# RMSNorm, gated delta-rule and short-convolution mixer, output projection, final norm

A Trainium2 kernel in Tile, and a series of changes to it. Each change is traced through the code, then its result is given.

For each half of the sequence a prologue normalises tiles of tokens, transposes them on TensorE and splits them into high and low float32r parts. The input projection then runs as a list of jobs, eight per head (k, q, v, c, h, b, sz, z), each over three column groups with 24 matmuls per group. Python generators (`prologue`, `gates`, `delta_blocks`, `delta_scan`) are interleaved with these jobs by `pump`, which follows the estimated clocks `clk` and `dve`; deferred Vector work waits in the queue `side`, which is emptied in order. `manual_schedule` lists PE, Activation, DVE and Pool, so these engines keep the order in which the code emits their instructions, while the `nc.sync` transfers are not listed. Tiles of one tag share `bufs` slots, Tile orders accesses to them, and the `done` keys keep the emission order consistent before the output projection, residual and final norm.

## The inputs

The reference program's inputs, by name, type and shape:

~~~text
x: float32 [1, 2048, 1024]
meta_tokens: float32 [16, 1024]
norm_g: float32 [1, 1024]
w_in: float32 [1, 1024, 8208]
dn_conv_w: float32 [1, 4, 3072]
dn_A_log: float32 [1, 8]
dn_dt_bias: float32 [1, 8]
dn_out_g: float32 [1, 128]
sc_conv_w: float32 [1, 3, 1024]
w_out: float32 [1, 2048, 1024]
final_g: float32 [1024]
~~~

## The kernel

This version passes the check below. Parts that the changes do not touch are left out, as marked.

~~~python
from collections import deque
from contextlib import ExitStack
import concourse.bass as bass
import concourse.tile as tile
from concourse import mybir
from concourse.masks import make_identity
from concourse._compat import with_exitstack
F32 = mybir.dt.float32
F32R = mybir.dt.float32r
AF = mybir.ActivationFunctionType
ALU = mybir.AluOpType
AX = mybir.AxisListType
PSUM = bass.MemoryType.PSUM
BF16 = mybir.dt.bfloat16
D = 1024
SEQ = 2048
NM = 16
NH = 8
HD = 128
KT = D // 128
HALF = 1024
NC = HALF // 128
EPS = 1e-6
NEG = -1e30
# ... lines 25 to 40 left out
):
# ... lines 42 to 50 left out
    ysd = tc.dram_tile([SEQ // 128, 128, 512], F32, name="ysd")
    ctx.enter_context(
        tc.manual_schedule(
            engines={
                mybir.EngineType.PE,
                mybir.EngineType.Activation,
                mybir.EngineType.DVE,
                mybir.EngineType.Pool,
            }
        )
    )
    clk = [0.0]
    dve = [0.0]
    streams = []
    side = deque()
    timed = []
    done = set()
    LAG = 0.7
    def V(cost):
        dve[0] = max(dve[0], clk[0]) + cost
    def start(gen):
        streams.append([gen, clk[0]])
    def pump():
        for st in list(streams):
            if st[1] <= clk[0]:
                try:
                    st[1] = clk[0] + next(st[0])
                except StopIteration:
                    streams.remove(st)
        while side and dve[0] < clk[0] + LAG:
            fn, cost = side.popleft()
            V(cost)
            fn()
        while timed and timed[0][0] <= clk[0]:
            timed.pop(0)[1]()
    def when_done(fn):
        timed.append((max(dve[0], clk[0]) + 0.3, fn))
    def require(*keys):
        while not all(k in done for k in keys):
            clk[0] += 0.2
            pump()
    def side_until(key):
        while key not in done:
            fn, cost = side.popleft()
            V(cost)
            fn()
    def later(fn, cost, key=None):
        def f():
            fn()
            if key is not None:
                done.add(key)
        side.append((f, cost))
    def mmr(out_, n, **kw):
        nc.tensor.matmul(out_, **kw)
        clk[0] += max(n / 2400.0, 0.107)
    def mmf(out_, cost=0.218, **kw):
        nc.tensor.matmul(out_, start=kw.pop("start", True), stop=kw.pop("stop", True), **kw)
        clk[0] += cost
    def tr(out_, in_, n=128):
        nc.tensor.transpose(out=out_, in_=in_, identity=ident[:n, :n])
        clk[0] += 0.109
    cp = ctx.enter_context(tc.tile_pool(name="cp", bufs=1))
    pmm = ctx.enter_context(tc.tile_pool(name="pmm", bufs=3, space=PSUM))
    pta = ctx.enter_context(tc.tile_pool(name="pta", bufs=2, space=PSUM))
    prec = ctx.enter_context(tc.tile_pool(name="prec", bufs=2, space=PSUM))
    po = ctx.enter_context(tc.tile_pool(name="po", bufs=1, space=PSUM))
    def ptile(pool, tag, shape):
        return pool.tile(shape, F32, tag=tag, name=tag)
    ident = cp.tile([128, 128], F32, tag="ident", name="ident")
    make_identity(nc, ident)
    nhalf = cp.tile([128, 8], F32, tag="nhalf", name="nhalf")
    nc.gpsimd.memset(nhalf, -0.5)
    def power(y, a, n, np_=128):
        nc.gpsimd.tensor_tensor(out=y, in0=a, in1=nhalf[:np_, :n], op=ALU.pow)
    def newton(dst, a, y, t):
        nc.vector.tensor_tensor(out=t, in0=y, in1=y, op=ALU.mult)
        nc.vector.scalar_tensor_tensor(t, t, -0.5, a, op0=ALU.mult, op1=ALU.mult)
        nc.vector.scalar_tensor_tensor(dst, t, 1.5, y, op0=ALU.add, op1=ALU.mult)
        V(0.21)
    ph1 = ExitStack()
    hp = ph1.enter_context(tc.tile_pool(name="hp", bufs=1, side="left", reuse_waits="tile"))
    wp = ph1.enter_context(tc.tile_pool(name="wp", bufs=2, side="left", reuse_waits="tile"))
    sp = ph1.enter_context(tc.tile_pool(name="sp", bufs=1, side="left", reuse_waits="tile"))
    phd = ExitStack()
    dp = phd.enter_context(tc.tile_pool(name="dp", bufs=1, side="right", reuse_waits="tile"))
    vp = phd.enter_context(tc.tile_pool(name="vp", bufs=2, side="right", reuse_waits="tile"))
    pp = phd.enter_context(tc.tile_pool(name="pp", bufs=1, side="right", reuse_waits="tile"))
    def vt(pool, shape, tag, **kw):
        return pool.tile(shape, kw.pop("dt", F32), tag=tag, name=tag, **kw)
    prow = vt(sp, [128, 3 + 1040], "raw", bufs=2)[:, :128]
    nc.sync.dma_start(prow[0:96], dn_conv_w[0].rearrange("j (t p) -> (j t) p", p=128))
    nc.sync.dma_start(prow[96:120], sc_conv_w[0].rearrange("j (t p) -> (j t) p", p=128))
# ... lines 143 to 147 left out
    nc.sync.dma_start(pcol[:, 128:129], dn_out_g.rearrange("o p -> p o"))
    def tap(j, t):
        return pcol[:, j * 24 + t : j * 24 + t + 1]
    def stap(j, t):
        return pcol[:, 96 + j * 8 + t : 97 + j * 8 + t]
# ... lines 153 to 157 left out
    W = vt(pp, [128, NC, 128], "W")
    X = vt(pp, [128, NC, 64], "X")
# ... lines 160 to 166 left out
    def constants():
# ... lines 168 to 174 left out
            base=0,
            channel_multiplier=-1,
        )
        nc.gpsimd.memset(qcar, 0.0)
        nc.gpsimd.memset(ucar, 0.0)
        nc.gpsimd.memset(W, 0.0)
        nc.gpsimd.memset(X[0:64], 0.0)
        nc.gpsimd.memset(eyep, 0.0)
        for q in range(4):
            for m in range(8):
                nc.gpsimd.memset(eyep[32 * q : 32 * q + 32, m, 8 * q + m : 8 * q + m + 1], 1.0)
        nc.sync.dma_start(negA, dn_A_log.partition_broadcast(128).rearrange("p o h -> p (o h)"))
        nc.sync.dma_start(dtb, dn_dt_bias.partition_broadcast(128).rearrange("p o h -> p (o h)"))
        nc.scalar.activation(negA, negA, AF.Exp)
        nc.vector.tensor_scalar(negA, negA, -1.0, None, op0=ALU.mult)
        wabr = vt(sp, [128, 3 + 1040], "raw", bufs=2)[:, :128].rearrange("p (k c) -> p k c", c=16)
        nc.sync.dma_start(wabr, win[:, :, 4096:4112])
        nc.scalar.activation(wab[:, :, 0:16], wabr, AF.Copy)
        nc.vector.tensor_tensor(out=wab[:, :, 16:32], in0=wabr, in1=wab[:, :, 0:16], op=ALU.subtract)
    groups = (
        ((0, 400, 0, 3), (400, 384, 3, 3), (784, 256, 6, 2)),
        ((0, 384, 0, 3), (384, 384, 3, 3), (768, 256, 6, 2)),
    )
    NTOK = (1040, 1024)
    Hs = {}
    def prologue(hf):
        m0 = NM if hf == 0 else 0
        hi, lo = {}, {}
        Hs[hf] = (hi, lo)
        tiles = ([(0, NM, 0)] if hf == 0 else []) + [
            (m0 + 128 * c, 128, 0 if c < 3 else 1 if c < 6 else 2) for c in range(NC)
        ]
        xts = {}
        def load(i):
            col, n, g = tiles[i]
            if hf == 0:
                xt = vt(sp, [128, 3 + 1040], f"sc_{'cuy'[i % 3]}")
            else:
                xt = vt(sp, [128, 3 + 1040], "raw", bufs=2)
            xts[i] = xt = xt[:n, :D]
            nc.sync.dma_start(xt, meta_tokens if n == NM else xs[hf * HALF + col - m0 :][:128])
        def norm(i):
            n = tiles[i][1]
            xt = xts[i]
            ms = vt(vp, [128, 1], "ms")[:n]
            if i % 2 == 0:
                nc.scalar.activation(junk[:n], xt, AF.Square, accum_out=ms)
                nc.vector.tensor_scalar(ms, ms, 1.0 / D, EPS, op0=ALU.mult, op1=ALU.add)
            else:
                st = vt(vp, [128, 2, 6], "st")[:n]
                mv = vt(vp, [128, 2], "mv")[:n]
                for j in range(2):
                    nc.vector.bn_stats(out=st[:, j, :], in_=xt[:, 512 * j : 512 * j + 512])
                nc.vector.bn_aggr(out=mv, in_=st)
                nc.vector.scalar_tensor_tensor(
                    ms, mv[:, 0:1], mv[:, 0:1], mv[:, 1:2], op0=ALU.mult, op1=ALU.add
                )
                nc.vector.tensor_scalar(ms, ms, EPS, None, op0=ALU.add)
                V(1.3)
            y, t, rs = (vt(vp, [128, 1], f"px{a}")[:n] for a in "ytr")
            power(y, ms, 1, n)
            newton(rs, ms, y, t)
            nc.vector.tensor_scalar(xt, xt, rs, None, op0=ALU.mult)
            V(0.65)
        def turn(i, kk):
            col, n, g = tiles[i]
            off = col - groups[hf][g][0]
            pt = ptile(pta, "ta", [128, 4, 128])
            for k in range(4):
                kx = kk * 4 + k
                tr(pt[:, k, :n], xts[i][:, kx * 128 : kx * 128 + 128], n)
            for k in range(4):
                kx = kk * 4 + k
                nc.scalar.activation(hi[g][:, kx, off : off + n], pt[:, k, :n], AF.Copy, scale=ngc[kx])
            for k in range(4):
                kx = kk * 4 + k
                h_ = hi[g][:, kx, off : off + n]
                nc.vector.scalar_tensor_tensor(
                    lo[g][:, kx, off : off + n], pt[:, k, :n], ngc[kx], h_, op0=ALU.mult, op1=ALU.subtract
                )
            V(0.8)
        depth = 3 if hf == 0 else 2
        for i in range(depth):
            load(i)
        yield 0.5
        norm(0)
        for i, (col, n, g) in enumerate(tiles):
            yield 0.3
            if i + 1 < len(tiles):
                norm(i + 1)
            if g not in hi:
                while hf and ("free", g) not in done:
                    yield 0.2
                n0 = groups[0][g][1]
                hi[g] = vt(hp, [128, KT, n0], f"hh{g}", dt=F32R)
                lo[g] = vt(hp, [128, KT, n0], f"hl{g}", dt=F32R)
            yield 0.3
            turn(i, 0)
            yield 0.6
            turn(i, 1)
            if i + depth < len(tiles):
                load(i + depth)
            if i + 1 == len(tiles) or tiles[i + 1][2] != g:
                done.add(("h", hf, g))
    G = {}
    def gates(hf):
        m0 = NM if hf == 0 else 0
        nch = 9 if hf == 0 else 8
        Wd = NH * nch
        hi, lo = Hs[hf]
        abT = vt(sp, [128, 3 + 1040], "sc_c")[:32]
        for g, (g0, n, _, _) in enumerate(groups[hf]):
            pm = ptile(pmm, "mm", [128, 512])
            for s, src in enumerate((hi[g], lo[g])):
                for k in range(KT):
                    mmr(
                        pm[:32, :n],
                        n,
                        lhsT=wab[:, k, :],
                        rhs=src[:, k, :n],
                        start=(s == 0 and k == 0),
                        stop=(s == 1 and k == KT - 1),
                    )
            nc.scalar.activation(abT[:, g0 : g0 + n], pm[:32, :n], AF.Copy)
            yield 0.0
        done.add(("ab", hf))
        yield 0.6
        pt = ptile(pta, "ta", [128, 512])
        ab2 = vt(dp, [128, 9, 32], "ab2")
        for c in range(NC):
            tr(pt[:, c * 32 : c * 32 + 32], abT[:, m0 + 128 * c : m0 + 128 * c + 128], 32)
        nc.vector.tensor_copy(ab2[:, 0:8, :].rearrange("p c m -> p (c m)"), pt[:, :256])
        if hf == 0:
            nc.vector.memset(ab2[:, 8, :], 0.0)
            pt = ptile(pta, "ta", [128, 512])
            tr(pt[:NM, :32], abT[:, 0:NM], 32)
            nc.vector.tensor_copy(ab2[:NM, 8, :], pt[:NM, :32])
        yield 0.6
        def sm(tag, lead=()):
            return vt(dp, [128, *lead, NH, nch], tag)
        def hc(lo_):
            return ab2[:, :nch, lo_ : lo_ + 8].rearrange("p c h -> p h c")
# ... lines 317 to 320 left out
        tt(out=a, in0=a, in1=dtb.unsqueeze(2).to_broadcast([128, NH, nch]), op=ALU.add)
        ts(e[:, 0], a, -1.0, None, op0=ALU.mult)
        tt(out=e[:, 0], in0=e[:, 0], in1=a, op=ALU.min)
        ts(e[:, 2], b, 0.0, None, op0=ALU.min)
        ts(e[:, 1], b, -1.0, None, op0=ALU.mult)
        tt(out=e[:, 1], in0=e[:, 1], in1=b, op=ALU.min)
        nc.scalar.activation(e, e, AF.Exp)
        V(1.1)
        yield 2.0
        beta = vt(vp, [128, NH, nch], f"beta{hf}", bufs=1)
        ts(t, e[:, 1], 1.0, None, op0=ALU.add)
        nc.vector.reciprocal(t, t)
        tt(out=beta, in0=t, in1=e[:, 2], op=ALU.mult)
        ts(t, e[:, 0], 2.0, None, op0=ALU.add)
        nc.vector.reciprocal(t, t)
        tt(out=s, in0=t, in1=e[:, 0], op=ALU.mult)
# ... lines 337 to 340 left out
        for d_ in (13, 11, 9, 7, 5, 3):
            tt(out=t, in0=t, in1=s2, op=ALU.mult)
            ts(t, t, 1.0 / d_, None, op0=ALU.add)
            V(0.3)
            yield 0.6
        tt(out=t, in0=t, in1=s2, op=ALU.mult)
        stt(t, t, 1.0, s, op0=ALU.add, op1=ALU.mult)
        ts(a, a, 0.0, None, op0=ALU.max)
        stt(t, t, 2.0, a, op0=ALU.mult, op1=ALU.add)
        tt(out=t, in0=t, in1=negA.unsqueeze(2).to_broadcast([128, NH, nch]), op=ALU.mult)
        V(0.7)
        yield 1.2
        gcum = vt(vp, [128, NH, nch], f"gcum{hf}", bufs=1)
        gf = gcum.rearrange("p h c -> p (h c)")
        pt = ptile(pta, "ta", [128, 512])
        mmf(pt[:, :Wd], lhsT=triu, rhs=t.rearrange("p h c -> p (h c)"))
        nc.vector.tensor_copy(gf, pt[:, :Wd])
        neg = vt(vp, [128, NH, nch], f"neg{hf}", bufs=1)
        nc.scalar.activation(neg, gcum, AF.Exp)
        ts(neg, neg, -1.0, None, op0=ALU.mult)
        yield 1.5
        pt = ptile(pta, "ta", [128, 512])
# ... lines 363 to 366 left out
        G[hf] = dict(beta=beta, gcum=gcum, neg=neg, nch=nch)
        yield 2.0
        done.add(("G", hf))
    class Job:
        def __init__(self, hf, col, init, consume, fin=None, skip=False):
            self.hf, self.col, self.init, self.consume, self.fin, self.skip = (
                hf,
                col,
                init,
                consume,
                fin,
                skip,
            )
            self.begun = False
    jobs = []
    accs = []
    def load_w(j):
        if j < len(jobs):
            J = jobs[j]
            J.wr = vt(wp, [128, KT, 128], "wr")
            nc.sync.dma_start(J.wr, win[:, :, J.col : J.col + 128])
    def split_w(j):
        if j >= len(jobs):
            return
        J = jobs[j]
        J.wh = vt(wp, [128, KT, 128], "wh", dt=F32R)
        J.wl = vt(wp, [128, KT, 128], "wl", dt=F32R)
        nc.scalar.activation(J.wh, J.wr, AF.Copy)
        def half(i):
            s_ = slice(4 * i, 4 * i + 4)
            nc.vector.tensor_tensor(out=J.wl[:, s_], in0=J.wr[:, s_], in1=J.wh[:, s_], op=ALU.subtract)
            if i == 1:
                load_w(j + 2)
        later(lambda: half(0), 0.6)
        later(lambda: half(1), 0.6, ("w", j))
    def run_group(j, g):
        J = jobs[j]
        hf = J.hf
        require(("h", hf, g))
        if not J.begun:
            J.begun = True
            if J.init:
                J.init()
            side_until(("w", j))
        hi, lo = Hs[hf]
        g0, n, c0, ncg = groups[hf][g]
        b = n - 128 * ncg if J.skip else 0
        pm = ptile(pmm, "mm", [128, 512])
        o_ = pm[:, : n - b]
        step = 4 if n > 256 else 6
        q = 0
        for k in range(KT):
            for w_, h_ in ((J.wh, hi), (J.wh, lo), (J.wl, hi)):
                mmr(o_, n - b, lhsT=w_[:, k, :], rhs=h_[g][:, k, b:n], start=(q == 0), stop=(q == 23))
                q += 1
                if q % step == 0 and q < 24:
                    pump()
        J.consume(g, g0, n, c0, ncg, pm)
        pump()
        if g == 2:
            if J.fin:
                J.fin()
            split_w(j + 2)
    def conv_job(hf, s, col, t, pre, emit):
        st = {}
        def init():
            pre()
            st["raw"] = raw = vt(sp, [128, 3 + 1040], "raw", bufs=2)
            nc.gpsimd.tensor_copy(raw[:, 0:3], qcar[:, t, :])
        def consume(g, g0, n, c0, ncg, pm):
            raw = st["raw"]
            nc.scalar.activation(raw[:, 3 + g0 : 3 + g0 + n], pm[:, :n], AF.Copy)
            if len(accs) >= 3:
                require(accs[-3])
            accs.append(("conv", hf, t, g))
            a = vt(vp, [128, 400], "acc", bufs=3)[:, :n]
            nc.scalar.activation(a, pm[:, :n], AF.Copy, scale=tap(3, t))
            def more(j):
                nc.vector.scalar_tensor_tensor(
                    a, raw[:, g0 + j : g0 + j + n], tap(j, t), a, op0=ALU.mult, op1=ALU.add
                )
                if j == 0:
                    when_done(last)
            def last():
                emit(g, g0, n, c0, ncg, a)
                done.add(("conv", hf, t, g))
            c = n / 960.0 + 0.16
            later(lambda: more(2), c)
            later(lambda: more(1), c)
            later(lambda: more(0), c)
        def fin():
            if hf == 0:
                raw = st["raw"]
                nc.scalar.activation(qcar[:, t, :], raw[:, NTOK[0] : NTOK[0] + 3], AF.Copy)
        return Job(hf, col, init, consume, fin)
    slot = {}
    def slot_jobs(hf, s):
        m0 = NM if hf == 0 else 0
        i = hf * NH + s
        d = slot[i] = {}
        def pre_k():
            if i >= 2:
                require(("scan", i - 2))
            d["kq"] = vt(dp, [128, NC, 2, 128], "kq", bufs=2)
            d["km"] = vt(dp, [128, NM], "km", bufs=2) if hf == 0 else None
        def pre_v():
            if i >= 1:
                require(("vr", i - 1))
            d["vT"] = vt(dp, [128, 1040], "vT")
        def to_kq(w):
            def f(g, g0, n, c0, ncg, a):
                mm_ = n - 128 * ncg
                if mm_ and w == 0:
                    nc.scalar.activation(d["km"], a[:, :mm_], AF.Silu)
                nc.scalar.activation(
                    d["kq"][:, c0 : c0 + ncg, w, :], a[:, mm_:].rearrange("p (c j) -> p c j", j=128), AF.Silu
                )
            return f
        def to_v(g, g0, n, c0, ncg, a):
            nc.scalar.activation(d["vT"][:, g0 : g0 + n], a, AF.Silu)
        def pre_z():
            if i >= 1:
                require(("out", i - 1))
            d["zs"] = vt(dp, [128, HALF], "zs")
        def on_gate(g, g0, n, c0, ncg, pm):
            nc.scalar.activation(d["zs"][:, 128 * c0 : 128 * (c0 + ncg)], pm[:, : 128 * ncg], AF.Silu)
        def fin_z():
            done.add(("z", i))
        kj = conv_job(hf, s, D + s * 128, 8 + s, pre_k, to_kq(0))
        qj = conv_job(hf, s, s * 128, s, lambda: None, to_kq(1))
        vj = conv_job(hf, s, 2 * D + s * 128, 16 + s, pre_v, to_v)
        zj = Job(hf, 3 * D + s * 128, pre_z, on_gate, fin_z, skip=True)
        base = 4 * D + 16 + s * 128
        sc = {}
        def pre_c():
            require(("ab", hf))
            sc["c"] = vt(sp, [128, 3 + 1040], "sc_c")
        def pre_h():
            sc["u"] = vt(sp, [128, 3 + 1040], "sc_u")
            sc["y"] = vt(sp, [128, 3 + 1040], "sc_y")
            nc.gpsimd.tensor_copy(sc["u"][:, 0:2], ucar[:, s, :])
        def on_c(g, g0, n, c0, ncg, pm):
            nc.scalar.activation(sc["c"][:, g0 : g0 + n], pm[:, :n], AF.Copy)
        def on_h(g, g0, n, c0, ncg, pm):
            u = sc["u"]
            nc.vector.tensor_tensor(
                out=u[:, 2 + g0 : 2 + g0 + n], in0=pm[:, :n], in1=sc["c"][:, g0 : g0 + n], op=ALU.mult
            )
            V(n / 960.0 + 0.065)
            a = sc["y"][:, g0 : g0 + n]
            def first():
                nc.vector.tensor_scalar(a, u[:, g0 : g0 + n], stap(0, s), None, op0=ALU.mult)
            def more(j):
                nc.vector.scalar_tensor_tensor(
                    a, u[:, g0 + j : g0 + j + n], stap(j, s), a, op0=ALU.mult, op1=ALU.add
                )
            later(first, n / 1920.0 + 0.065)
            later(lambda: more(1), n / 960.0 + 0.065)
            later(lambda: more(2), n / 960.0 + 0.065, ("sc", i, g))
        def fin_h():
            if hf == 0:
                nc.scalar.activation(ucar[:, s, :], sc["u"][:, NTOK[0] : NTOK[0] + 2], AF.Copy)
        def on_b(g, g0, n, c0, ncg, pm):
            side_until(("sc", i, g))
            a = sc["y"][:, g0 + n - 128 * ncg : g0 + n]
            nc.vector.tensor_tensor(out=a, in0=pm[:, : 128 * ncg], in1=a, op=ALU.mult)
            V(0.5)
        def on_sz(g, g0, n, c0, ncg, pm):
            z_ = sc["c"][:, g0 : g0 + 128 * ncg]
            nc.scalar.activation(z_, pm[:, : 128 * ncg], AF.Silu)
            a = sc["y"][:, g0 + n - 128 * ncg : g0 + n]
            def f():
                nc.vector.tensor_tensor(out=a, in0=a, in1=z_, op=ALU.mult)
                t0 = hf * NC + c0
                nc.sync.dma_start(
                    mixd[t0 : t0 + ncg, :, 8 + s, :].rearrange("t p j -> p t j"),
                    a.rearrange("p (t j) -> p t j", j=128),
                )
            later(f, 0.5)
        cj = Job(hf, base + SCW, pre_c, on_c)
        hj = Job(hf, base + 2 * SCW, pre_h, on_h, fin_h)
        bj = Job(hf, base, None, on_b, skip=True)
        szj = Job(hf, base + 3 * SCW, None, on_sz, skip=True)
        return [kj, qj, vj, cj, hj, bj, szj, zj]
    SCW = D
    def substitution(nb, XT, prod, n, ncol):
        nc.vector.tensor_copy(XT[:, :, 0], prod[:, :, 0])
        p_ = nb.shape[0]
        for i in range(1, n):
            nrow = nb[:, 0:i, i].unsqueeze(1).to_broadcast([p_, ncol, i])
            nc.vector.scalar_tensor_tensor(
                prod[:, :, 0:i], nrow, -1.0, XT[:, :, 0:i], op0=ALU.mult, op1=ALU.mult
            )
            yield
            nc.vector.tensor_reduce(out=XT[:, :, i], in_=prod[:, :, 0 : i + 1], axis=AX.X, op=ALU.add)
            yield
# ... lines 563 to 576 left out
    def delta_blocks():
        for i in range(2 * NH):
            hf, hd = divmod(i, NH)
            m0 = NM if hf == 0 else 0
            d = slot[i]
            while not all(("conv", hf, t, 2) in done for t in (hd, 8 + hd)) or ("G", hf) not in done:
                yield 0.3
            g_ = G[hf]
            nch = g_["nch"]
            kq = d["kq"]
            E = vt(dp, [128, NC, 128], "E")
# ... lines 588 to 606 left out
            M = vt(dp, [128, NC, 128], "M")
            P = vt(dp, [128, NC, 128], "P", bufs=2)
            for b4 in range(2):
                cs = slice(4 * b4, 4 * b4 + 4)
                pms = []
                for c2 in range(2):
                    pm = ptile(pta, "ta", [128, 2, 2, 128])
                    pms.append(pm)
                    for c in range(2):
                        kc = kq[:, 4 * b4 + 2 * c2 + c]
# ... lines 617 to 623 left out
                for c2 in range(2):
# ... lines 625 to 636 left out
                    yield 0.5
                nc.vector.tensor_scalar(ssk[:, cs], ssk[:, cs], EPS, None, op0=ALU.add)
                V(0.07)
                power(py, ssk[:, cs], 4)
# ... lines 641 to 672 left out
            if hf == 0:
                yield from meta_inputs(hd, g_, d, Em)
                yield 4.0
            else:
                yield 8.0
            XT = vt(dp, [128, 8, 32], "XT")
            prod = vt(dp, [128, 8, 32], "prod")
            nc.gpsimd.tensor_copy(prod, eyep)
            rows = [substitution(nb, XT, prod, 32, 8)]
            if hf == 0:
                rows.append(d["meta_rows"])
            while rows:
                for r in list(rows):
                    try:
                        next(r)
                        V(0.27)
                    except StopIteration:
                        rows.remove(r)
                yield 0.5
            if hf == 0:
                yield from meta_state(d)
            for q in range(4):
                nc.sync.dma_start(
                    xtd[i % 2, 8 * q : 8 * q + 8].rearrange("m p i -> p m i"), XT[32 * q : 32 * q + 32]
                )
            while i and ("scan", i - 1) not in done:
                yield 0.3
            for b in range(4):
                nc.sync.dma_start(
                    W[32 * b : 32 * b + 32, :, 32 * b : 32 * b + 32], xtd[i % 2, :, 8 * b : 8 * b + 8, :]
                )
# ... lines 704 to 709 left out
            vr = vt(dp, [128, NC, 128], "vr")
            while ("conv", hf, 16 + hd, 2) not in done:
                yield 0.3
            for b4 in range(2):
# ... lines 714 to 717 left out
                for c in range(4):
                    cc = 4 * b4 + c
                    nc.scalar.activation(kd[:, cc], pk[:, c, :], AF.Copy, scale=cd[:, cc : cc + 1])
                yield 1.0
                pv = ptile(pta, "ta", [128, 4, 128])
                for c in range(4):
                    c0 = m0 + 128 * (4 * b4 + c)
                    tr(pv[:, c, :], d["vT"][:, c0 : c0 + 128])
                nc.vector.tensor_tensor(
                    out=vr[:, cs],
# ... lines 728 to 739 left out
                yield 1.0
            done.add(("vr", i))
            nc.scalar.activation(qd, qd, AF.Exp)
            yield 1.2
# ... lines 744 to 757 left out
            Q = vt(dp, [128, NC, 64], "Q")
# ... lines 759 to 767 left out
            for a in (0, 64):
                nc.scalar.activation(Q[a + 32 : a + 64, :, 0:32], p1[a + 32 : a + 64, :, 0:32], AF.Copy)
            yield 1.4
            p2 = ptile(pta, "ta", [128, NC, 64])
# ... lines 772 to 797 left out
    def meta_inputs(hd, g_, d, Em):
# ... lines 799 to 824 left out
        M = vt(dp, [NM, NM], "mM")
# ... lines 826 to 832 left out
        XT = vt(dp, [1, NM, NM], "mXT")
# ... lines 834 to 861 left out
    def delta_scan():
        for i in range(2 * NH):
# ... lines 864 to 868 left out
            S = d["S"] if hf == 0 else Sh[hd]
# ... lines 870 to 873 left out
            for b4 in range(2):
                cs = slice(4 * b4, 4 * b4 + 4)
                pout = ptile(po, "o", [128, 4, 128])
                for c4 in range(4):
# ... lines 878 to 888 left out
                    mmf(pv[:, :128], lhsT=W[:, c, :], rhs=y)
                    vn = vt(vp, [128, 128], "vn")
                    nc.scalar.activation(vn, pv[:, :128], AF.Copy)
                    yield STEP
                    last = c == NC - 1
                    if not (last and hf == 1):
                        pS = ptile(prec, "rec", [128, 512])
                        mmf(pS[:, :128], lhsT=kd[:, c, :], rhs=vn)
                        Sn = Sh[hd] if last else vt(vp, [128, 128], "S")
                        nc.vector.scalar_tensor_tensor(
                            Sn, S, egl[:, c : c + 1], pS[:, :128], op0=ALU.mult, op1=ALU.add
# ... lines 900 to 902 left out
                    S = Sn
                    yield STEP
                if b4 == 1:
                    done.add(("scan", i))
                for c4 in range(4):
                    c = 4 * b4 + c4
# ... lines 909 to 922 left out
                V(0.6)
                while ("z", i) not in done:
                    yield 0.3
                yield 1.2
# ... lines 927 to 940 left out
                yield 0.3
            done.add(("out", i))
    STEP = 1.6
    for hf in range(2):
        for s in range(NH):
            jobs += slot_jobs(hf, s)
    NJ = len(jobs)
    HJ = NJ // 2
    start(prologue(0))
    pump()
    load_w(0)
    load_w(1)
    constants()
    require(("h", 0, 0))
    split_w(0)
    split_w(1)
    start(delta_blocks())
    start(delta_scan())
    for hf in range(2):
        lo_, hi_ = hf * HJ, (hf + 1) * HJ
        for g in range(3):
            run_group(lo_, g)
            run_group(lo_ + 1, g)
        start(gates(hf))
        for j in range(lo_ + 2, hi_ - 2):
            if hf == 0 and j == hi_ - 4:
                start(prologue(1))
            for g in range(3):
                run_group(j, g)
        for g in range(3):
            run_group(hi_ - 2, g)
            run_group(hi_ - 1, g)
            if hf == 0:
                done.add(("free", g))
    while side or timed:
        clk[0] += 0.2
        pump()
    ph1.close()
    op = ctx.enter_context(tc.tile_pool(name="op", bufs=1, side="left", reuse_waits="tile"))
    oq = ctx.enter_context(tc.tile_pool(name="oq", bufs=2, side="left", reuse_waits="tile"))
    NT = SEQ // 128
    woh = [[None] * 16 for _ in range(2)]
    wol = [[None] * 16 for _ in range(2)]
    ss = cp.tile([128, NT, 4], F32, tag="oss", name="oss")
    ojk = vt(op, [128, 512], "ojk", dt=BF16)
    def load_wo(pool, n2, k):
        wr = vt(oq, [128, 512], "owr", bufs=2)
        nc.sync.dma_start(wr, wout[:, k, n2 * 512 : n2 * 512 + 512])
        a = vt(pool, [128, 512], f"oh{n2}_{k}", dt=F32R)
        b = vt(pool, [128, 512], f"ol{n2}_{k}", dt=F32R)
        nc.scalar.activation(a, wr, AF.Copy)
        nc.vector.tensor_tensor(out=b, in0=wr, in1=a, op=ALU.subtract)
        woh[n2][k], wol[n2][k] = a, b
    mixs = {}
    def load_mix(u, q):
        tt = units[u][0]
        mr = vt(oq, [128, 4, 128], "mr", bufs=2)
        nc.sync.dma_start(mr, mixd[tt, :, 4 * q : 4 * q + 4])
        mh = vt(oq, [128, 4, 128], f"mh{q}", dt=F32R)
        ml = vt(oq, [128, 4, 128], f"ml{q}", dt=F32R)
        nc.scalar.activation(mh, mr, AF.Copy)
        nc.vector.tensor_tensor(out=ml, in0=mr, in1=mh, op=ALU.subtract)
        mixs[u, q] = (mh, ml)
    def mm_out(pm, u, n2, k):
        mh, ml = mixs[u, k // 4]
        kk = k % 4
        mmr(pm, 512, lhsT=mh[:, kk, :], rhs=woh[n2][k], start=(k == 0), stop=False)
        mmr(pm, 512, lhsT=mh[:, kk, :], rhs=wol[n2][k], start=False, stop=False)
        mmr(pm, 512, lhsT=ml[:, kk, :], rhs=woh[n2][k], start=False, stop=(k == 15))
    def residual(pm, tt, n2, y):
        nc.vector.tensor_tensor(out=y, in0=pm, in1=y, op=ALU.add)
        V(0.6)
        nc.scalar.activation(ojk, y, AF.Square, accum_out=ss[:, tt, n2 : n2 + 1])
    NA = 10
# ... lines 1015 to 1017 left out
    def get_x(tt, n2, pool, tag):
        y = vt(pool, [128, 512], tag)
        nc.sync.dma_start(y, xs[tt * 128 : tt * 128 + 128, n2 * 512 : n2 * 512 + 512])
        return y
# ... lines 1022 to 1028 left out
    for k in range(16):
        for u in range(2):
            mm_out(pms[u], u, 0, k)
            pump()
    for u in range(2):
        residual(pms[u], u, 0, ys[u])
        nc.sync.dma_start(ysd[u], ys[u])
    def unit_mm(u, nxt):
        tt, n2 = units[u]
        pm = ptile(pmm, "mm", [128, 512])
        for k in range(16):
            if k % 4 == 0:
                side_until(("mix", u, k // 4))
            mm_out(pm, u, n2, k)
            pump()
            if k % 4 == 3 and nxt < len(units):
                later(lambda q=k // 4: load_mix(nxt, q), 0.6, ("mix", nxt, k // 4))
        return pm
    for q in range(4):
        later(lambda q=q: load_mix(2, q), 0.6, ("mix", 2, q))
    opened = {}
    def open_right():
        phd.close()
        o2 = opened["o2"] = ctx.enter_context(
            tc.tile_pool(name="o2", bufs=1, side="right", reuse_waits="tile")
        )
        opened["y2"] = ctx.enter_context(tc.tile_pool(name="y2", bufs=2, side="right", reuse_waits="tile"))
        fg = opened["fg"] = vt(o2, [128, D], "fg")
        nc.sync.dma_start(fg, final_g.partition_broadcast(128))
        for k in range(16):
            later(lambda k=k: load_wo(o2, 1, k), 0.6, ("wo", k))
    for u in range(2, NA):
        y = get_x(u, 0, oq, "ya")
        pm = unit_mm(u, u + 1)
        residual(pm, u, 0, y)
        nc.sync.dma_start(ysd[u], y)
        if not streams and not opened:
            open_right()
    while streams:
        clk[0] += 0.2
        pump()
    if not opened:
        open_right()
    side_until(("wo", 15))
    def finish(tt, y):
        s_ = ss[:, tt, :]
        nc.vector.tensor_tensor(out=s_[:, 2:3], in0=s_[:, 0:1], in1=s_[:, 1:2], op=ALU.add)
        nc.vector.tensor_scalar(s_[:, 2:3], s_[:, 2:3], 1.0 / D, EPS, op0=ALU.mult, op1=ALU.add)
        py, ptm, r = (vt(opened["y2"], [128, 1], f"f{a}") for a in "ytr")
        power(py, s_[:, 2:3], 1)
        newton(r, s_[:, 2:3], py, ptm)
        nc.vector.scalar_tensor_tensor(y, y, r, opened["fg"], op0=ALU.mult, op1=ALU.mult)
        V(1.3)
        nc.sync.dma_start(outs[tt * 128 : tt * 128 + 128], y)
# ... lines 1083 to 1103 left out
_INS = [
# ... lines 1105 to 1116 left out
_OUTS = [((1, SEQ, D), "float32")]
def kernel(**inputs):
# ... lines 1119 to 1125 left out
    for name in _INS:
        a = _np.ascontiguousarray(inputs[name])
        arrays[f"in_{name}_dram"] = a
        args.append(
            nc.dram_tensor(f"in_{name}_dram", a.shape, _mybir.dt.from_np(a.dtype), kind="ExternalInput").ap()
        )
    for i, (shape, dtype) in enumerate(_OUTS):
        dt = _mybir.dt.from_np(_np.dtype(dtype))
        args.append(nc.dram_tensor(f"out_{i}_dram", shape, dt, kind="ExternalOutput").ap())
# ... lines 1135 to 1140 left out
~~~

## The check

Each version is built for the chip and then run in the instruction-level simulator with its race detector on. The run must end, and the outputs must be finite and agree with the reference within bounds. A version can fail by a data race (a PSUM bank conflict among them), a semaphore race, a deadlock, NaN or inf, wrong values, a read of memory that it has not written, or a refusal by the build. The simulator fills memory that was never written with NaN and refuses most reads of bytes that still belong to an earlier tile. Tile gives a tile its slot at its first write; tiles of one tag take their slots in the order in which the code first writes them, while other ready work may be reordered; a deadlock over slots is found when the kernel is built.

## Change 1, to the kernel above

~~~diff
--- before.py
+++ after.py
@@ -207,8 +207,8 @@
         xts = {}
         def load(i):
             col, n, g = tiles[i]
-            if hf == 0:
-                xt = vt(sp, [128, 3 + 1040], f"sc_{'cuy'[i % 3]}")
+            if hf == 0 and i % 4 >= 2:
+                xt = vt(sp, [128, 3 + 1040], f"sc_{'uy'[i % 2]}")
             else:
                 xt = vt(sp, [128, 3 + 1040], "raw", bufs=2)
             xts[i] = xt = xt[:n, :D]
~~~

The change has `load` of the first half place tiles with `i % 4 >= 2` in `sc_u` or `sc_y` and the others in the two `raw` slots, where all rotated over `sc_c`, `sc_u` and `sc_y`. Two things are to be checked: whether `wabr` gets its `raw` slot without needing work queued behind its own readers, and whether `conv_job`'s `raw` tiles and the remaining prologue loads can always free one another's slots.

In code order the tag `raw` receives `prow`, `xts[0]`, `xts[1]` and then `wabr`. With `bufs=2`, the fourth tile needs the slot of `xts[0]` or `xts[1]`. The first `pump()` runs `prologue(0)` only to `yield 0.5`, so `constants()` emits the readers of `wabr` before `norm(0)`. Activation and DVE are in `manual_schedule`, and the Trainium skill's page "PSUM — Partial Sum Buffer" calls their queues strict FIFO.

On Activation the copy of `wabr` into `wab` stands before the `AF.Square` of `norm(0)`. On DVE the subtraction that reads `wabr` stands before the `bn_stats` of `norm(1)`. So the transfer into `wabr` waits for a slot, both slots wait for these norms, and the norms wait behind readers of `wabr`. Zero of two slots come free.

The second place has its own circle: the sixth pump of `run_group(0, 0)` emits `load(8)` between the `raw` tiles of jobs 0 and 1, and the `power` of `norm(8)` follows job 1's copy on Pool. The stuck prologue is met first.

Verdict: it deadlocks.

Result: the version deadlocked.

~~~text
DeadlockException: Deadlock detected!
Tile raw_185 (needed by I-186, InstDMACopy from kernel.py::191) is waiting for a slot of tag 'raw' (without tag= or offset=, a tile's tag is its name) of pool 'sp' (bufs=2); all of that tag's slots are held by raw_132, raw_134.
Tile sc_u_366 (needed by I-367, InstDMACopy from kernel.py::215) is waiting for a slot of tag 'sc_u' (without tag= or offset=, a tile's tag is its name) of pool 'sp' (bufs=1); all of that tag's slots are held by sc_u_136.
Tile wr_380 (needed by I-381, InstDMACopy from kernel.py::387) is waiting for a slot of tag 'wr' (without tag= or offset=, a tile's tag is its name) of pool 'wp' (bufs=2); all of that tag's slots are held by wr_138, wr_140.
[cut]
~~~

## Change 2, to the kernel above

This one passes the check and is taken as given; a later change starts from it.

~~~diff
--- before.py
+++ after.py
@@ -685,7 +685,7 @@
                 for r in list(rows):
                     try:
                         next(r)
-                        V(0.27)
+                        V(0.2)
                     except StopIteration:
                         rows.remove(r)
                 yield 0.5
@@ -972,9 +972,9 @@
             run_group(hi_ - 1, g)
             if hf == 0:
                 done.add(("free", g))
-    while side or timed:
-        clk[0] += 0.2
-        pump()
+    while side:
+        fn, cost = side.popleft()
+        fn()
     ph1.close()
     op = ctx.enter_context(tc.tile_pool(name="op", bufs=1, side="left", reuse_waits="tile"))
     oq = ctx.enter_context(tc.tile_pool(name="oq", bufs=2, side="left", reuse_waits="tile"))
~~~

## Change 3, on top of change 2

~~~diff
--- before.py
+++ after.py
@@ -63,7 +63,6 @@
     dve = [0.0]
     streams = []
     side = deque()
-    timed = []
     done = set()
     LAG = 0.7
     def V(cost):
@@ -81,10 +80,6 @@
             fn, cost = side.popleft()
             V(cost)
             fn()
-        while timed and timed[0][0] <= clk[0]:
-            timed.pop(0)[1]()
-    def when_done(fn):
-        timed.append((max(dve[0], clk[0]) + 0.3, fn))
     def require(*keys):
         while not all(k in done for k in keys):
             clk[0] += 0.2
@@ -379,7 +374,6 @@
             )
             self.begun = False
     jobs = []
-    accs = []
     def load_w(j):
         if j < len(jobs):
             J = jobs[j]
@@ -436,24 +430,21 @@
         def consume(g, g0, n, c0, ncg, pm):
             raw = st["raw"]
             nc.scalar.activation(raw[:, 3 + g0 : 3 + g0 + n], pm[:, :n], AF.Copy)
-            if len(accs) >= 3:
-                require(accs[-3])
-            accs.append(("conv", hf, t, g))
-            a = vt(vp, [128, 400], "acc", bufs=3)[:, :n]
-            nc.scalar.activation(a, pm[:, :n], AF.Copy, scale=tap(3, t))
+            a = {}
+            def first():
+                a["a"] = vt(vp, [128, 400], "acc", bufs=3)[:, :n]
+                nc.vector.tensor_scalar(a["a"], raw[:, g0 : g0 + n], tap(0, t), None, op0=ALU.mult)
             def more(j):
                 nc.vector.scalar_tensor_tensor(
-                    a, raw[:, g0 + j : g0 + j + n], tap(j, t), a, op0=ALU.mult, op1=ALU.add
-                )
-                if j == 0:
-                    when_done(last)
-            def last():
-                emit(g, g0, n, c0, ncg, a)
-                done.add(("conv", hf, t, g))
-            c = n / 960.0 + 0.16
+                    a["a"], raw[:, g0 + j : g0 + j + n], tap(j, t), a["a"], op0=ALU.mult, op1=ALU.add
+                )
+                if j == 3:
+                    emit(g, g0, n, c0, ncg, a["a"])
+            c = n / 960.0 + 0.065
+            later(first, n / 1920.0 + 0.065)
+            later(lambda: more(1), c)
             later(lambda: more(2), c)
-            later(lambda: more(1), c)
-            later(lambda: more(0), c)
+            later(lambda: more(3), c, ("conv", hf, t, g))
         def fin():
             if hf == 0:
                 raw = st["raw"]
@@ -500,7 +491,7 @@
         sc = {}
         def pre_c():
             require(("ab", hf))
-            sc["c"] = vt(sp, [128, 3 + 1040], "sc_c")
+            sc["c"] = vt(sp, [128, 1040], "sc_c")
         def pre_h():
             sc["u"] = vt(sp, [128, 3 + 1040], "sc_u")
             sc["y"] = vt(sp, [128, 3 + 1040], "sc_y")
~~~

The change removes `timed`, computes all four convolution taps on the Vector engine from `raw`, calls `emit` directly after the last tap, and declares `sc["c"]` with 1040 columns. Two things are to be checked: whether every `raw` column read by `first` and `more` is written beforehand, and whether each `acc` slot is released by instructions that do not wait behind its next writer.

`init` writes `raw[:, 0:3]`, and each `consume` writes columns `3 + g0` to `g0 + n + 2` before it queues its taps. Tap j reads `g0 + j` to `g0 + j + n - 1`, so the last tap ends at `g0 + n + 2`. The groups of half 0 abut at 400 and 784, those of half 1 at 384 and 768. Columns `g0` to `g0 + 2` are therefore the carry or the previous group's last three. Tap 3 now multiplies the copy of `pm` in `raw`, the same term as before. Every column is written.

`first` makes and writes an `acc` tile when it leaves `side`. Its four items are appended together, and `pump` and `side_until` both take from the left. So `more(3)` and the `AF.Silu` reads of one group are emitted before the next group's `first`. With three slots, the `first` of group m + 3 follows the `emit` of group m on every queue, and none of the releasing instructions reads the new tile. The key is set after `emit`, as its waiters need.

`sc["c"]` is used up to 784 + 256 = 1040, its declared width.

Verdict: it passes the check.

Result: the version passed the check.

## Change 4, on top of change 3

~~~diff
--- before.py
+++ after.py
@@ -182,7 +182,7 @@
         nc.sync.dma_start(dtb, dn_dt_bias.partition_broadcast(128).rearrange("p o h -> p (o h)"))
         nc.scalar.activation(negA, negA, AF.Exp)
         nc.vector.tensor_scalar(negA, negA, -1.0, None, op0=ALU.mult)
-        wabr = vt(sp, [128, 3 + 1040], "raw", bufs=2)[:, :128].rearrange("p (k c) -> p k c", c=16)
+        wabr = vt(sp, [128, 1040], "sc_c")[:, :128].rearrange("p (k c) -> p k c", c=16)
         nc.sync.dma_start(wabr, win[:, :, 4096:4112])
         nc.scalar.activation(wab[:, :, 0:16], wabr, AF.Copy)
         nc.vector.tensor_tensor(out=wab[:, :, 16:32], in0=wabr, in1=wab[:, :, 0:16], op=ALU.subtract)
@@ -491,7 +491,7 @@
         sc = {}
         def pre_c():
             require(("ab", hf))
-            sc["c"] = vt(sp, [128, 1040], "sc_c")
+            sc["c"] = vt(sp, [128, 3 + 1040], "sc_c")
         def pre_h():
             sc["u"] = vt(sp, [128, 3 + 1040], "sc_u")
             sc["y"] = vt(sp, [128, 3 + 1040], "sc_y")
~~~

The change moves the staging tile `wabr` from tag `raw` to tag `sc_c` and declares `sc["c"]` with 1043 columns again. Two things are to be checked: whether the single `sc_c` slot is released by the prologue's `xts[0]` without work queued behind the instructions that read `wabr`, and whether the `sc_c` slot is large enough for every tile of that tag despite their different widths.

The tag `sc_c` has `bufs=1`. `load(0)` takes `'cuy'[0]`, so `xts[0]` holds the slot from the first `pump()`, which stops at `yield 0.5`. `constants()` then emits the transfer into `wabr`, the second tile of this tag, and its two readers. `norm(0)` is emitted only afterwards, inside `require(("h", 0, 0))`. Activation is listed in `manual_schedule`, and the Trainium skill's page "PSUM — Partial Sum Buffer" states that the ScalarE queue is strict FIFO.

The circle has four steps. The transfer into `wabr` waits for the one slot. That slot waits for `norm(0)` and `turn(0, ...)` to finish with `xts[0]`. The `AF.Square` of `norm(0)` stands on Activation behind the copy `nc.scalar.activation(wab[:, :, 0:16], wabr, AF.Copy)`. That copy waits for the transfer. One slot is held and none can come free.

The widths are harmless: a slot takes the largest tile of its tag, 1043 columns, and `wabr` asks for 1040 and uses 128. The build stops at the slot.

Verdict: it deadlocks.

Result: the version deadlocked.

~~~text
DeadlockException: Deadlock detected!
Tile sc_c_185 (needed by I-186, InstDMACopy from kernel.py::186) is waiting for a slot of tag 'sc_c' (without tag= or offset=, a tile's tag is its name) of pool 'sp' (bufs=1); all of that tag's slots are held by sc_c_132.
Tile sc_u_283 (needed by I-284, InstDMACopy from kernel.py::210) is waiting for a slot of tag 'sc_u' (without tag= or offset=, a tile's tag is its name) of pool 'sp' (bufs=1); all of that tag's slots are held by sc_u_134.
Tile sc_y_327 (needed by I-328, InstDMACopy from kernel.py::210) is waiting for a slot of tag 'sc_y' (without tag= or offset=, a tile's tag is its name) of pool 'sp' (bufs=1); all of that tag's slots are held by sc_y_136.
[cut]
~~~

## Change 5, on top of change 3

~~~diff
--- before.py
+++ after.py
@@ -182,7 +182,7 @@
         nc.sync.dma_start(dtb, dn_dt_bias.partition_broadcast(128).rearrange("p o h -> p (o h)"))
         nc.scalar.activation(negA, negA, AF.Exp)
         nc.vector.tensor_scalar(negA, negA, -1.0, None, op0=ALU.mult)
-        wabr = vt(sp, [128, 3 + 1040], "raw", bufs=2)[:, :128].rearrange("p (k c) -> p k c", c=16)
+        wabr = vt(sp, [128, 1040], "sc_c")[:, :128].rearrange("p (k c) -> p k c", c=16)
         nc.sync.dma_start(wabr, win[:, :, 4096:4112])
         nc.scalar.activation(wab[:, :, 0:16], wabr, AF.Copy)
         nc.vector.tensor_tensor(out=wab[:, :, 16:32], in0=wabr, in1=wab[:, :, 0:16], op=ALU.subtract)
@@ -202,8 +202,8 @@
         xts = {}
         def load(i):
             col, n, g = tiles[i]
-            if hf == 0:
-                xt = vt(sp, [128, 3 + 1040], f"sc_{'cuy'[i % 3]}")
+            if hf == 0 and i % 4 >= 2:
+                xt = vt(sp, [128, 3 + 1040], f"sc_{'uy'[i % 2]}")
             else:
                 xt = vt(sp, [128, 3 + 1040], "raw", bufs=2)
             xts[i] = xt = xt[:n, :D]
@@ -248,7 +248,7 @@
                     lo[g][:, kx, off : off + n], pt[:, k, :n], ngc[kx], h_, op0=ALU.mult, op1=ALU.subtract
                 )
             V(0.8)
-        depth = 3 if hf == 0 else 2
+        depth = 4 if hf == 0 else 2
         for i in range(depth):
             load(i)
         yield 0.5
@@ -277,7 +277,7 @@
         nch = 9 if hf == 0 else 8
         Wd = NH * nch
         hi, lo = Hs[hf]
-        abT = vt(sp, [128, 3 + 1040], "sc_c")[:32]
+        abT = vt(sp, [128, 1040], "sc_c")[:32]
         for g, (g0, n, _, _) in enumerate(groups[hf]):
             pm = ptile(pmm, "mm", [128, 512])
             for s, src in enumerate((hi[g], lo[g])):
~~~

The change moves `wabr` to `sc_c`, spreads the first half's prologue loads over `raw`, `sc_u` and `sc_y` with depth 4, and narrows `abT` to 1040 columns. Two things are to be checked: whether `wabr` finds `sc_c` free when `constants` needs it, and whether the first `conv_job` copy into `raw` can get a slot without blocking the `norm` and `turn` work that releases it.

No prologue load names `sc_c` now: indices 2, 3, 6 and 7 go to `sc_u` and `sc_y`, the others to `raw`. `wabr` is the first tile of `sc_c` and finds it free, and `abT` uses columns up to 1040 only.

The tiles of `raw` after `xts[4]` and `xts[5]` come from `run_group(0, 0)`. Job 0's copy from `qcar` takes the slot of `xts[4]`, whose `norm(4)` was emitted earlier. The group pumps six times, after each 4 * 400 / 2400 = 0.67 of `clk`, and each pump resumes the prologue once; a tile takes three resumptions. The third emits `turn(4, 1)` and `load(8)`, which takes the slot of `xts[5]`. The sixth emits `turn(5, 1)`.

`run_group(1, 0)` then emits job 1's copy on Pool, before `norm(7)` and `norm(8)`. It waits for a slot. `xts[8]` stays until `norm(8)` and `turn(8, ...)`, and the `power` of `norm(8)` is behind that copy on Pool. Job 0's `raw` stays until its group 2, whose Activation copies follow job 1's group 0 write. Both slots are held for ever.

Verdict: it deadlocks.

Result: the version deadlocked.

~~~text
DeadlockException: Deadlock detected!
Tile raw_493 (needed by I-494, InstTensorCopy from kernel.py::429) is waiting for a slot of tag 'raw' (without tag= or offset=, a tile's tag is its name) of pool 'sp' (bufs=2); all of that tag's slots are held by raw_378, raw_441.
Tile wr_780 (needed by I-781, InstDMACopy from kernel.py::381) is waiting for a slot of tag 'wr' (without tag= or offset=, a tile's tag is its name) of pool 'wp' (bufs=2); all of that tag's slots are held by wr_382, wr_497.
If the tiles on a line above must be live at the same time, raise bufs= for their tag or give some of them another tag.
  line 1126, in kernel: with _tile.TileContext(nc) as tc:
~~~

## Change 6, on top of change 3

~~~diff
--- before.py
+++ after.py
@@ -202,8 +202,8 @@
         xts = {}
         def load(i):
             col, n, g = tiles[i]
-            if hf == 0:
-                xt = vt(sp, [128, 3 + 1040], f"sc_{'cuy'[i % 3]}")
+            if hf == 0 and i % 4 >= 2:
+                xt = vt(sp, [128, 3 + 1040], f"sc_{'uy'[i % 2]}")
             else:
                 xt = vt(sp, [128, 3 + 1040], "raw", bufs=2)
             xts[i] = xt = xt[:n, :D]
@@ -491,7 +491,7 @@
         sc = {}
         def pre_c():
             require(("ab", hf))
-            sc["c"] = vt(sp, [128, 1040], "sc_c")
+            sc["c"] = vt(sp, [128, 3 + 1040], "sc_c")
         def pre_h():
             sc["u"] = vt(sp, [128, 3 + 1040], "sc_u")
             sc["y"] = vt(sp, [128, 3 + 1040], "sc_y")
~~~

The change places the first half's prologue tiles in `raw`, or in `sc_u` and `sc_y` where `i % 4 >= 2`, and declares `sc["c"]` with 1043 columns. Two things are to be checked: whether `conv_job`'s `raw` tiles leave a slot for every later prologue load they depend on, and whether the `raw` slot that `wabr` takes is released by work preceding its reader on the Scalar engine.

At entry to `run_group(0, 0)` the prologue stands at the first yield of `i = 4`. The group pumps six times, and each pump resumes it once, three resumptions per tile. The sixth emits `turn(5, 1)` and, with depth 3, `load(8)`. So `raw` receives job 0's tile, `xts[8]` and job 1's tile in that order. Job 1's copy on Pool waits for a slot, while the `power` of `norm(8)`, which must precede the release of `xts[8]`, stands behind it on Pool. This place is a circle, but it lies behind the start-up.

At start-up the order of `raw` is `prow`, `xts[0]`, `xts[1]`, `wabr`, in two slots. `wabr` needs one of the two prologue tiles gone. `constants()` is emitted while the prologue stands at `yield 0.5`. On Activation the copy of `wabr` precedes the `AF.Square` of `norm(0)`, and on DVE its subtraction precedes the `bn_stats` of `norm(1)`. The transfer waits for a slot, the slots wait for the norms, and the norms wait for the transfer's readers. The prologue stops here first.

Verdict: it deadlocks.

Result: the version deadlocked.

~~~text
DeadlockException: Deadlock detected!
Tile raw_185 (needed by I-186, InstDMACopy from kernel.py::186) is waiting for a slot of tag 'raw' (without tag= or offset=, a tile's tag is its name) of pool 'sp' (bufs=2); all of that tag's slots are held by raw_132, raw_134.
Tile sc_u_366 (needed by I-367, InstDMACopy from kernel.py::210) is waiting for a slot of tag 'sc_u' (without tag= or offset=, a tile's tag is its name) of pool 'sp' (bufs=1); all of that tag's slots are held by sc_u_136.
Tile wr_380 (needed by I-381, InstDMACopy from kernel.py::381) is waiting for a slot of tag 'wr' (without tag= or offset=, a tile's tag is its name) of pool 'wp' (bufs=2); all of that tag's slots are held by wr_138, wr_140.
[cut]
~~~

## Change 7, to the kernel above

~~~diff
--- before.py
+++ after.py
@@ -253,7 +253,7 @@
                     lo[g][:, kx, off : off + n], pt[:, k, :n], ngc[kx], h_, op0=ALU.mult, op1=ALU.subtract
                 )
             V(0.8)
-        depth = 3 if hf == 0 else 2
+        depth = 4 if hf == 0 else 2
         for i in range(depth):
             load(i)
         yield 0.5
@@ -282,7 +282,7 @@
         nch = 9 if hf == 0 else 8
         Wd = NH * nch
         hi, lo = Hs[hf]
-        abT = vt(sp, [128, 3 + 1040], "sc_c")[:32]
+        abT = vt(sp, [128, 1040], "sc_c")[:32]
         for g, (g0, n, _, _) in enumerate(groups[hf]):
             pm = ptile(pmm, "mm", [128, 512])
             for s, src in enumerate((hi[g], lo[g])):
~~~

The change raises the first half's prologue depth from 3 to 4 loads and declares `abT` with 1040 columns instead of 1043. Two things are to be checked: whether `load(3)`, waiting for the `sc_c` slot of `xts[0]`, leaves free every transfer that the release of `xts[0]` needs, and whether 1040 columns cover all that `gates` writes to and reads from `abT`.

`load(3)` maps to `'cuy'[0]` and waits for the one `sc_c` slot, held by `xts[0]` until `norm(0)` and both `turn(0, ...)` are through. On Activation `norm(0)` stands behind the copy of `wabr`, whose transfer is emitted after `load(3)`. Both are `nc.sync` transfers, and `manual_schedule` lists PE, Activation, DVE and Pool only, so a ready transfer may pass one that lacks a slot. `wabr` is the second tile in the two slots of `raw`, and the two `wr` loads have two slots. They are ready, and `xts[0]` is released.

Each later `load(i + 4)` takes the slot of tile i + 1. Its first reader `norm(i + 4)` is emitted in pass i + 3, after `turn(i + 1, 1)`, so no reader stands before the release it needs. For `xts[3]`, `norm(3)` comes in pass 2, after `turn(0, 1)`.

`gates` writes `abT` in 0:400, 400:784 and 784:1040. It reads 0:16 and chunks from `m0 = 16`, the last ending at 16 + 8 * 128 = 1040. Half 1 stops at 1024. All columns exist and are written.

Verdict: it passes the check.

Result: the version passed the check.
